# A change to a kernel

A Trainium2 kernel in raw Bass. Each change is traced through the code before it is run; then its result is given, and at the end why.

## The inputs

From the reference program:

~~~python
D_MODEL = 1024
BATCH = 1
SEQ = 256
DEPTH = 2
N_MEM = 256
N_MIXERS = 2
D_MIX = D_MODEL
ML_HEADS = 4
ML_HEAD_DIM = 192
ML_WIDTH = ML_HEADS * ML_HEAD_DIM
ML_CHUNK = 64
RG_WIDTH = 768
RG_BLOCKS = 8
RG_BLOCK_DIM = RG_WIDTH // RG_BLOCKS
RG_CONV = 4
RG_C = 8.0
XA_HEADS = 4
XA_HEAD_DIM = 64
XA_WIDTH = XA_HEADS * XA_HEAD_DIM
PEER_HEADS = 8
PEER_KEYS = 128
PEER_EXPERTS = PEER_KEYS * PEER_KEYS
PEER_HALF = 128
PEER_QDIM = 2 * PEER_HALF
PEER_TOPK = 16
PEER_TOK_BLOCK = 128
DN_ALPHA = (2 * DEPTH) ** 0.25
DN_BETA = (8 * DEPTH) ** -0.25
LN_EPS = 1e-5
N_A = (DEPTH + 1) // 2
N_B = DEPTH // 2
ML_IN = 4 * ML_WIDTH + 2 * ML_HEADS + XA_WIDTH
RG_IN = 2 * RG_WIDTH + XA_WIDTH
N_MIXERS_2 = 4
D_FF = 2816
EPS = 1e-6
S5_GROUP = 16
S5_GROUPS = D_MODEL // S5_GROUP
S5_STATE = 64
DT_MIN = 1e-3
DT_MAX = 1e-1
CONV_W = 31
GM_CHUNK = 128
GM_E = 2 * D_MODEL
GM_HEADS = 8
HEAD_DIM = 64
AT_HEADS = D_MODEL // HEAD_DIM
PATTERNS = ((128, 1), (512, 4), (2048, 16))
BLOCK = 128
def setup_inputs(seed=0):
    out = dict(first_inputs(seed))
    for name, value in second_inputs(seed + 1).items():
        if name != "x":
            out[name + "_2"] = value
    return out
def setup_inputs(seed=0):
    import zlib
    import numpy as np
    out = dict(_drawn_inputs(seed))
    spreads = {}
    factors = {'mlstm_norm_g': 8.0,
     'rglru_conv_b': 5.814,
     'rglru_b_a': 43.955,
     'rglru_b_x': 24.697,
     'peer_w_q': 5.595,
     'peer_subkeys': 5.583,
     'peer_u': 6.181,
     'peer_v': 5.592,
     's5_a_re_2': 200.0,
     's5_b_glu_2': 8.0,
     'cv_b_in_2': 8.0,
     'cv_dw_b_2': 5.117,
     'cv_ln_b_2': 8.0,
     'cv_b_out_2': 6.207,
     's5_a_im_2': 26.712,
     's5_log_dt_2': 28.576,
     's5_b_re_2': 37.168,
     's5_b_im_2': 36.848,
     's5_c_re_2': 37.264,
     's5_c_im_2': 37.32}
    for name, (base, spread) in spreads.items():
        noise = np.random.default_rng([zlib.crc32(name.encode()), seed]).standard_normal(out[name].shape)
        drawn = base * np.exp(spread * noise) if base else spread * noise
        out[name] = __import__('jax').numpy.asarray(drawn.astype(out[name].dtype))
    for name, factor in factors.items():
        out[name] = (out[name] * factor).astype(out[name].dtype)
    return out
~~~

## The kernel

This version passes the check below. Parts that the changes do not touch are left out, as marked.

~~~python
from contextlib import ExitStack
import numpy as np
import concourse.bass as bass
from concourse import mybir
ACT = mybir.ActivationFunctionType
ALU = mybir.AluOpType
AX = mybir.AxisListType.X
F32 = mybir.dt.float32
F32R = mybir.dt.float32r
U32 = mybir.dt.uint32
P = 128
S = 256
TT = S // P
D = 1024
KD = D // P
DEPTH = 2
ALPHA = (2 * DEPTH) ** 0.25
# ... lines 18 to 27 left out
PR_HEADS, PR_K = 8, 16
PR_KEYS = 128
# ... lines 30 to 36 left out
BANKS = 4
HI_SLOTS = 6
U_SLOTS = V_SLOTS = 8
# ... lines 40 to 42 left out
        self.who, self.found, self.n = who, found, 0
    def step(self, label=None):
        self.n += 1
        if label is not None:
            self.found[label] = (self.who, self.n)
        return 1
def weight_plan(A):
    plan = []
    def columns(name, w, c0, n, p=P):
        plan.append((name, w.rearrange("(k p) n -> p k n", p=p)[:, :, c0:c0 + n], p, w.shape[0] // p, n))
    def rows(name, w, r0, k, p=P):
        plan.append((name, w[r0:r0 + k * p, :].rearrange("(k p) n -> p k n", p=p), p, k, w.shape[1]))
    def mix_out(i, p_main, k_main):
        w = A["w_out"][i]
        for c in range(k_main // 2):
            rows(f"wout{i}.{c}", w, 2 * c * p_main, 2, p_main)
        rows(f"wout{i}.x", w, k_main * p_main, 2)
# ... lines 60 to 65 left out
    def ffn(l, s):
# ... lines 67 to 69 left out
        for c in range(FF_T // 2):
            rows(f"w2.{l}{s}.{c}", A["ffn_w2_2"][l, s // 2], 256 * c, 2)
# ... lines 72 to 84 left out
    plan.append(("r.a", A["rglru_w_a"][0].rearrange("g i j -> i g j"), RG_D, RG_B, RG_D))
    plan.append(("r.i", A["rglru_w_x"][0].rearrange("g i j -> i g j"), RG_D, RG_B, RG_D))
# ... lines 87 to 91 left out
    for l in range(DEPTH):
        ffn(l, 0)
        if l == 0:
# ... lines 95 to 98 left out
            for c in range(4):
                rows(f"s.out{c}", A["s5_w_out_2"][0], 256 * c, 2)
        else:
            for c in range(4):
                columns(f"c.a{c}", A["cv_w_in_2"][0], 256 * c, 256)
                columns(f"c.g{c}", A["cv_w_in_2"][0], D + 256 * c, 256)
            for c in range(4):
                rows(f"c.out{c}", A["cv_w_out_2"][0], 256 * c, 2)
        ffn(l, 2)
    return plan
def slots_of(names, slots, start, fixed=()):
    at, last, fills = start, {}, {}
    place = {}
    for name in names:
        if (name[:3] == "w1." or name in ("s.in0", "c.a0")) and at % 2:
            at += 1
        for first, slot in fixed:
            while name == first and at % slots != slot:
# ... lines 117 to 123 left out
def row_plan(A):
    g = [("mnorm", A["mlstm_norm_g"][0])]
    for i in range(DEPTH):
        g += [(f"ln1g{i}", A["ln1_g"][i]), (f"ln1b{i}", A["ln1_b"][i]), (f"ln2g{i}", A["ln2_g"][i]), (f"ln2b{i}", A["ln2_b"][i])]
    for l in range(DEPTH):
# ... lines 129 to 134 left out
COL_PRE, COL_D, COL_GLU, COL_BIN, COL_DWB, COL_LNG, COL_LNB = 0, 48, 56, 64, 80, 88, 96
COL_ROWS = 104
RG_CB, RG_BA, RG_BX, RG_LAM = 32, 40, 48, 56
def build(nc, A, out, known):
    found = {}
# ... lines 140 to 146 left out
    with ctx:
        base = {}
        def sb(name, shape, dt=F32):
            base[name] = -(-nc.sbuf_base // 32) * 32
            return ctx.enter_context(nc.sbuf_tensor(name, shape, dt))
        def over(name, which, at, *shape):
            return nc.alloc_sbuf_tensor_at(name, [P, *shape], F32R, offset=base[which] + 4 * at)
        names = (["pe_steps", "act_steps", "dve_steps", "pool_steps", "params", "tokens", "memory", "stored"]
                 + [f"weights{i}" for i in range(RING)] + [f"rows{i}" for i in range(ROWS)]
                 + [f"u_rows{i}" for i in range(U_SLOTS)] + [f"v_rows{i}" for i in range(V_SLOTS)]
                 + ["s5_b", "s5_c"])
        sems = {n: ctx.enter_context(nc.semaphore(n)) for n in names}
        pe_steps, act_steps, dve_steps, pool_steps, params, tokens, memory, stored, s5_b, s5_c = (
            sems[n] for n in ("pe_steps", "act_steps", "dve_steps", "pool_steps", "params", "tokens", "memory", "stored", "s5_b", "s5_c"))
        def by(label):
            who, n = known[label] if known is not None else ("pe_steps", 1)
            return sems[who], n
        def count_of(label):
            return by(label)[1]
# ... lines 166 to 171 left out
        x_tok = sb("x_tok", [P, TT, D])
        x_fm = sb("x_fm", [P, KD, S])
        mix_fm = sb("mix_fm", [P, RG_B + 2, S])
        rowb = sb("rowb", [P, ROWS, D])
        k_mem = sb("k_mem", [P, DEPTH, 2, S])
        v_mem = sb("v_mem", [P, DEPTH, TT, XA_W])
# ... lines 178 to 182 left out
        skT = sb("skT", [P, 2 * DEPTH, PR_KEYS])
        mask32 = sb("mask32", [P, 32])
        iota16 = sb("iota16", [P, PR_K])
        stat = sb("stat", [P, 64])
        arena = sb("arena", [P, ARENA])
        ps = ctx.enter_context(nc.psum_tensor("ps", [P, BANKS, 512], F32))
# ... lines 189 to 200 left out
        def x_tile(t, k):
            return x_tok[:, t, 128 * k:128 * k + 128]
        block = ctx.enter_context(nc.Block())
        TE = Steps("pe_steps", found)
        AC = Steps("act_steps", found)
        VE = Steps("dve_steps", found)
        PO = Steps("pool_steps", found)
        act, dve, pool, pe = nc.scalar, nc.vector, nc.gpsimd, nc.tensor
        engine_of = {"pe_steps": pe, "act_steps": act, "dve_steps": dve, "pool_steps": pool}
        tiles, tile_bank = [], {}
        def open_tile(name):
            i = len(tiles)
            if i >= BANKS:
                pe.wait_ge(*by("read " + tiles[i - BANKS]))
# ... lines 215 to 220 stand in the diff
        def chunk(name, e=None):
            _, _, p, k, n = chunks[chunk_at[name]]
            slot, fill, _ = ring_at[name]
            if e is not None:
                engine_of[e.who].wait_ge(sems[f"weights{slot}"], 16 * fill)
            return ring[0:p, slot, 0:k * n].rearrange("p (k n) -> p k n", k=k)
        def mm(o, l, r, first, last):
# ... lines 228 to 235 left out
        def act_split(name):
            slot, fill, _ = ring_at[name]
            last = hi_at[name][2]
            if last is not None:
                act.wait_ge(pe_steps, count_of("used " + last))
            act.wait_ge(sems[f"weights{slot}"], 16 * fill)
            act.copy(parts(name)[0], flat(name, ring, slot)).then_inc(act_steps, AC.step("hi " + name))
        def dve_split(name):
            slot, fill, _ = ring_at[name]
            hi, lo = parts(name)
            dve.wait_ge(act_steps, count_of("hi " + name))
            dve.wait_ge(sems[f"weights{slot}"], 16 * fill)
            dve.tensor_tensor(lo, flat(name, ring, slot), hi.bitcast(F32), ALU.subtract).then_inc(dve_steps, VE.step("lo " + name))
# ... lines 249 to 262 left out
        def row(name, e):
            i = rows_at[name]
            engine_of[e.who].wait_ge(sems[f"rows{i % ROWS}"], 16 * (i // ROWS + 1))
# ... lines 266 to 288 left out
        def release(name):
            found[f"used {name}"] = (TE.who, TE.n)
# ... lines 291 to 367 left out
        def act_attention_exps(i, p_of, heads):
            for h in heads:
                act.wait_ge(dve_steps, count_of(f"xmax{i}.{h}"))
                o = tile_of(AC, f"xs{i}.{h}")
                for t in range(TT):
                    act.activation(p_of(h)[:, t, :], o[:, 256 * t:256 * t + 256], ACT.Exp,
                                           bias=stat[:, 2 * h + t:2 * h + t + 1], scale=XA_DH ** -0.5,
# ... lines 375 to 378 left out
                o = tile_of(AC, f"xpT{i}.{h}")
                act.copy(pT_of(h).rearrange("p a b -> p (a b)"), o).then_inc(act_steps, AC.step(f"xpT{i}.{h} ready"))
                found[f"read xpT{i}.{h}"] = (AC.who, AC.n)
        def act_attention_out(i, m0):
            for pair in range(2):
                o = tile_of(AC, f"xo{i}.{pair}")
                act.copy(mix_fm[:, m0 + pair, :], o[:, 0:256]).then_inc(act_steps, AC.step(f"read xo{i}.{pair}"))
            found[f"xa{i} ready"] = (AC.who, AC.n)
# ... lines 387 to 392 stand in the diff
            for h in range(2):
                dve.bn_stats(ln_bn[:, t, h, :], x_tok[:, t, 512 * h:512 * h + 512]).then_inc(dve_steps, VE.step())
        def dve_ln_centred(t, g):
            dve.scalar_tensor_tensor(x_tok[:, t, :], x_tok[:, t, :], ln_ag[:, t, 0:1], row(g, VE), ALU.subtract, ALU.mult).then_inc(
                dve_steps, VE.step(f"row {g}"))
        def dve_ln_scaled(t, b, label):
            dve.scalar_tensor_tensor(x_tok[:, t, :], x_tok[:, t, :], ln_std[:, t:t + 1], row(b, VE), ALU.mult, ALU.add).then_inc(
                dve_steps, VE.step(label))
        def dve_mix_ln(i, t):
            g, b = f"ln1g{i}", f"ln1b{i}"
            dve.wait_ge(pe_steps, count_of(f"acc mix{i}.{t}"))
            dve_ln_sum(t)
# ... lines 405 to 410 left out
            dve.tensor_scalar(ln_std[:, t:t + 1], ln_ag[:, t, 1:2], LN_EPS, None, ALU.add).then_inc(dve_steps, VE.step(f"var mix{i}.{t}"))
            dve_ln_centred(t, g)
            dve.wait_ge(act_steps, count_of(f"std mix{i}.{t}"))
            dve.reciprocal(ln_std[:, t:t + 1], ln_std[:, t:t + 1]).then_inc(dve_steps, VE.step())
            dve.wait_ge(dve_steps, VE.n)
            dve_ln_scaled(t, b, f"x xp{i}.{t}")
            dve.wait_ge(dve_steps, VE.n)
            found[f"row {b}"] = (VE.who, VE.n)
# ... lines 419 to 426 stand in the diff
                dve_ln_stats(t)
                dve.wait_ge(dve_steps, VE.n)
                dve.bn_aggr(ln_ag[:, t, :], ln_bn[:, t, :, :].rearrange("p a b -> p (a b)")).then_inc(dve_steps, VE.step())
                dve.wait_ge(dve_steps, VE.n)
                dve.tensor_scalar(ln_std[:, t:t + 1], ln_ag[:, t, 1:2], LN_EPS, None, ALU.add).then_inc(dve_steps, VE.step(f"var peer{i}.{t}"))
            elif part == 2:
                dve_ln_centred(t, g)
            else:
# ... lines 435 to 441 left out
                found[f"x {('xrt', 'ffn00')[i]}.{t}"] = (VE.who, VE.n)
# ... lines 443 to 446 left out
        def x_transposed(name, e, out_of, scale=None, func=None):
            for c in range(KD // 2):
                who = (AC, VE)[c % 2]
                if who is not e:
                    continue
                o = tile_of(e, f"{name}.{c}")
                if scale is None:
                    dst = out_of[:, 2 * c:2 * c + 2, :].rearrange("p a b -> p (a b)")
                    ins = act.copy(dst, o) if e is AC else dve.tensor_copy(dst, o)
                    ins.then_inc(sems[e.who], e.step(f"read {name}.{c}"))
                else:
                    for k in range(2):
                        dst, sc = out_of[:, 2 * c + k, :], scale[:, 2 * c + k:2 * c + k + 1]
                        if e is AC:
                            ins = act.activation(dst, o[:, 256 * k:256 * k + 256], ACT.Copy, scale=sc)
                        else:
                            ins = dve.tensor_scalar(dst, o[:, 256 * k:256 * k + 256], sc, None, ALU.mult)
                        ins.then_inc(sems[e.who], e.step(f"read {name}.{c}"))
# ... lines 465 to 468 left out
        st_k = area(608, 2 * DEPTH, P)
        st_dt = area(1120, 2)
        st_d = area(1122, 32)
        mem_tok, mem_fm = area(2048, TT, D), area(23952, KD, S)
        def sp_inputs():
            nc.sync.dma_start(mem_tok, A["mem"][0].rearrange("(t p) d -> p t d", p=P)).then_inc(memory, landed("memory", "mem loaded"))
        def sp_weights():
            for i, (name, src, p, k, n) in enumerate(chunks):
                if i == 2:
                    nc.sync.dma_start(x_tok[:, :, :], A["x"][0].rearrange("(t p) d -> p t d", p=P)).then_inc(tokens, landed("tokens", "x loaded"))
                    nc.sync.wait_ge(memory, count_of("mem loaded"))
                slot, _, last = ring_at[name]
                if name in HELD:
                    nc.sync.wait_ge(pe_steps, count_of(f"v used {HELD[name]}"))
                if last is not None:
                    nc.sync.wait_ge(pe_steps, count_of("used " + last))
                nc.sync.dma_start(ring[0:p, slot, 0:k * n].rearrange("p (k n) -> p k n", k=k), src).then_inc(sems[f"weights{slot}"], landed(f"weights{slot}", f"chunk {name}"))
        HELD = {"r.x2": TT * PR_HEADS * PR_K - 10, "w1.00.1": 2 * TT * PR_HEADS * PR_K - 10}
# ... lines 487 to 529 left out
        def dve_setup():
# ... lines 531 to 538 left out
            dve.tensor_copy(iota16[:, :], iota_i[:, 0:PR_K]).then_inc(dve_steps, VE.step())
# ... lines 540 to 675 left out
        def act_mlstm():
# ... lines 677 to 680 left out
            act.activation(g_e[0:4, :], g_e[0:4, :], ACT.Exp, scale=-1.0).then_inc(act_steps, AC.step())
# ... lines 682 to 684 left out
            for c in (1, 3, 5):
# ... lines 686 to 688 left out
                if c == 1:
                    act.wait_ge(dve_steps, count_of("guard sum"))
                    act.activation(g_e[0:4, :], g_e[0:4, :], ACT.Exp, scale=-1.0).then_inc(act_steps, AC.step("gates done"))
# ... lines 692 to 722 left out
        def dve_mlstm():
# ... lines 724 to 755 left out
            def value_chunk(c):
                o = tile_of(VE, f"m.{6 + c}").rearrange("p (t n) -> p t n", t=TT)
                at = 256 * c
                while at < 256 * c + 256:
# ... lines 760 to 823 left out
        u_ring, v_ring = area(0, U_SLOTS, D), area(8192, V_SLOTS, D)
        qT = area(20480, 2, 2, S)
        sc = area(16384, TT, 2 * PR_HEADS * PR_KEYS)
        diag = area(23952, PR_K, P)
        def small(at, slots, *shape):
            n = int(np.prod(shape))
            return [area(at + n * s, *shape) for s in range(slots)]
        sv, si_u, si_f = small(21784, 2, 2, PR_K), small(21848, 2, 2, PR_K), small(21912, 2, 2, PR_K)
        cand, eq = small(21976, 1, PR_K, PR_K)[0], area(22232, 2 * PR_K, PR_K)
        fv, fi = small(22744, 2, PR_K), small(22776, 2, PR_K)
        ab_u, ab_f, ids = area(22808, 2, PR_K), area(22840, 2, PR_K), area(22872, 2, PR_K)
        ix = small(22904, 4, PR_K)
# ... lines 836 to 841 stand in the diff
                    ins = mm(o[:, 256 * (t - ts[0]) + 128 * half:256 * (t - ts[0]) + 128 * half + 128],
                             qT[:, h % 2, half, tokens_of(t)], skT[:, 2 * i + half, :], True, True)
            return ins
        def pe_head_of_tile(i, h, t):
            w = chunk(f"wq{i}.{h}", TE)
            wait_features(f"xp{i}", t)
            o = open_tile(f"pq{i}.{h}.{t}")
            for half in range(2):
# ... lines 850 to 855 left out
        def pe_peer(i):
# ... lines 857 to 871 left out
            for j in range(NJ):
                t = j // PR_HEADS
                if j == PR_HEADS:
                    pe.wait_ge(dve_steps, count_of(f"u used {PR_K * (NJ * i + j) - 1}"))
                for k in range(PR_K):
                    if j == 0 and k == 8:
                        query(2)
                        query_scores(2)
                    if j + 3 < PR_HEADS and k == (4 if j else 10):
                        query(j + 3)
                    if j + 3 < PR_HEADS and k == (10 if j else 14):
                        query_scores(j + 3)
# ... lines 884 to 903 stand in the diff
                act.wait_ge(dve_steps, count_of(f"nmax {i}.{j}"))
                act.activation(ex[b], fv[b], ACT.Exp, bias=nmx[b], accum_out=sm[b]).then_inc(act_steps, AC.step(f"ex {i}.{j}"))
            def read_head_of_tile(h, t):
                o = tile_of(AC, f"pq{i}.{h}.{t}")
                act.copy(qT[:, h, :, tokens_of(t)], o[:, 0:256].rearrange("p (a n) -> p a n", a=2)).then_inc(act_steps, AC.step(f"read pq{i}.{h}.{t}"))
                o = tile_of(AC, f"ps{i}.{h}.{t}")
                act.copy(sc[:, t, 256 * h:256 * h + 256], o[:, 0:256]).then_inc(act_steps, AC.step(f"read ps{i}.{h}.{t}"))
            for t in range(TT):
# ... lines 912 to 918 left out
                act_plain(f"xp{i}", t)
                for h in range(2 - t):
                    read_head_of_tile(h, t)
            def read_head(h):
                o = tile_of(AC, f"pq{i}.{h}")
                act.copy(qT[:, h % 2, :, :].rearrange("p a b -> p (a b)"), o).then_inc(act_steps, AC.step(f"read pq{i}.{h}"))
                o = tile_of(AC, f"ps{i}.{h}")
                act.copy(sc[:, :, 256 * h:256 * h + 256], o.rearrange("p (t n) -> p t n", t=TT)).then_inc(act_steps, AC.step(f"read ps{i}.{h}"))
            for j in range(NJ):
# ... lines 928 to 939 stand in the diff
                if j == 0:
                    read_head(2)
                    numerators(1)
                if j + 3 < PR_HEADS:
                    read_head(j + 3)
                    if j == 1:
                        read_head_of_tile(1, 1)
                    if j + 3 == PR_HEADS - 1:
# ... lines 948 to 953 stand in the diff
            dve.wait_ge(dve_steps, VE.n)
            dve.max_index(out_i[:, a], out_v[:, a], s).then_inc(dve_steps, VE.step())
            dve.wait_ge(dve_steps, VE.n)
            dve.match_replace(s, out_v[:, a], s, NEG).then_inc(dve_steps, VE.step())
            dve.wait_ge(dve_steps, VE.n)
            dve.max(out_v[:, b], s).then_inc(dve_steps, VE.step())
            dve.wait_ge(dve_steps, VE.n)
            dve.max_index(out_i[:, b], out_v[:, b], s).then_inc(dve_steps, VE.step())
            dve.wait_ge(dve_steps, VE.n)
        def dve_select(i, j):
            t, h, b = j // PR_HEADS, j % PR_HEADS, j % 2
# ... lines 965 to 968 left out
            for p in range(2):
                dve_topk(sv[b][:, p, :], si_u[b][:, p, :].bitcast(U32), sc[:, t, 256 * h + 128 * p:256 * h + 128 * p + 128])
            dve.tensor_scalar(si_f[b][:, 0, :], si_u[b][:, 0, :].bitcast(U32), float(PR_KEYS * i), None, ALU.add).then_inc(dve_steps, VE.step())
            dve.tensor_copy(si_f[b][:, 1, :], si_u[b][:, 1, :].bitcast(U32)).then_inc(dve_steps, VE.step())
            dve.tensor_tensor(cand, sv[b][:, 0, :].unsqueeze(2).to_broadcast([P, PR_K, PR_K]),
                                     sv[b][:, 1, :].unsqueeze(1).to_broadcast([P, PR_K, PR_K]), ALU.add).then_inc(dve_steps, VE.step())
# ... lines 975 to 984 left out
            dve.tensor_tensor(eq, ab_f.rearrange("p a b -> p (a b)").unsqueeze(2).to_broadcast([P, 2 * PR_K, PR_K]),
                                     iota16[:, :].unsqueeze(1).to_broadcast([P, 2 * PR_K, PR_K]), ALU.is_equal).then_inc(dve_steps, VE.step())
            dve.wait_ge(dve_steps, VE.n)
            eq4 = eq.rearrange("p (a b) c -> p a b c", a=2)
            dve.tensor_tensor(eq4, eq4, si_f[b].unsqueeze(2).to_broadcast([P, 2, PR_K, PR_K]), ALU.mult).then_inc(dve_steps, VE.step())
# ... lines 990 to 992 left out
            if j >= 4:
                dve.wait_ge(pe_steps, count_of(f"v used {PR_K * (NJ * i + j - 4) + PR_K - 1}"))
            dve.scalar_tensor_tensor(ix[j % 4].bitcast(U32), ids[:, 0, :], float(PR_KEYS), ids[:, 1, :], ALU.mult, ALU.add).then_inc(dve_steps, VE.step(f"ix {i}.{j}"))
# ... lines 996 to 998 left out
        def act_x_row(i, t):
# ... lines 1000 to 1003 left out
            for half in range(2):
                act.copy(x_row(t)[:, 512 * half:512 * half + 512], x_tok[:, t, 512 * half:512 * half + 512]).then_inc(act_steps, AC.step(f"x row {i}.{t}"))
        def dve_dots(i, j, k0, k1):
            t, b = j // PR_HEADS, j % 2
            if k0 == 0 and j >= 2:
                dve.wait_ge(act_steps, count_of(f"gelu {i}.{j - 2}"))
            if k0 == 0 and j % PR_HEADS == 0:
                dve.wait_ge(act_steps, count_of(f"x row {i}.{t}"))
            for k in range(k0, k1):
                g = PR_K * (NJ * i + j) + k
                dve.wait_ge(sems[f"u_rows{g % U_SLOTS}"], 16 * (g // U_SLOTS + 1))
                r = u_ring[:, g % U_SLOTS, :]
                dve.tensor_tensor_reduce(r, r, x_row(t), 1.0, 0.0, ALU.mult, ALU.add, dots[b][:, k:k + 1]).then_inc(dve_steps, VE.step(f"u used {g}"))
            found[f"dots {i}.{j}{coef_part(j, k1 - 1)[1]}"] = (VE.who, VE.n)
        def dve_coef(i, j, k=0):
            b = j % 2
            picks, part = coef_part(j, k)
            if k == 0:
                dve.wait_ge(act_steps, count_of(f"ex {i}.{j}"))
                dve.reciprocal(sm[b], sm[b]).then_inc(dve_steps, VE.step())
                dve.wait_ge(dve_steps, VE.n)
            dve.wait_ge(act_steps, count_of(f"gelu {i}.{j}{part}"))
            if j >= 2:
                dve.wait_ge(act_steps, count_of(f"diag {i}.{j - 2}.{PR_K - 1}"))
# ... lines 1028 to 1033 stand in the diff
            for j in range(NJ):
                if j == NJ - 1:
                    dve_coef(i, j - 1)
                dve_dots(i, j, 0, 2)
                if 0 < j < NJ - 1:
                    dve_coef(i, j - 1, 8 if j == 1 else 0)
                dve_dots(i, j, 2, 4)
                if PR_HEADS + 2 <= j < PR_HEADS + 5:
                    dve_peer_ln(i, 0, (0, 2, 3)[j - PR_HEADS - 2])
                dve_dots(i, j, 4, 8)
                if j in (0, NJ - 1):
                    dve_dots(i, j, 8, 10)
                    dve_coef(i, j)
                if j + 1 < NJ:
# ... lines 1048 to 1059 stand in the diff
        u_table, v_table = (A[n].rearrange("l e d -> (l e) d") for n in ("peer_u", "peer_v"))
        def pool_peer(i):
            def gather(j, k, ring_, sem_, slots, used, table):
                g = PR_K * (NJ * i + j) + k
                if g >= slots:
                    pool.wait_ge(*by(f"{used} used {g - slots}"))
                pool.indirect_dma_start(ring_[:, g % slots, :], None, table,
                                                  bass.IndirectOffsetOnAxis(ix[j % 4][:, k:k + 1].bitcast(U32), 0),
                                                  element_offset=0).then_inc(sems[f"{sem_}{g % slots}"], landed(f"{sem_}{g % slots}", f"{sem_} {g}"))
            def values(j, k):
# ... lines 1070 to 1073 left out
                at = PR_K * (j - 1) + k
                if j < NJ - 1:
                    return [at]
                if j == NJ - 1:
                    first = PR_K * (j - 1)
# ... lines 1079 to 1082 left out
            for j in range(NJ + 1):
                if j < NJ:
                    pool.wait_ge(dve_steps, count_of(f"ix {i}.{j}"))
                for k in range(PR_K):
                    if j < NJ:
                        gather(j, k, u_ring, "u_rows", U_SLOTS, "u", u_table)
                    for v in values(j, k):
                        gather(v // PR_K, v % PR_K, v_ring, "v_rows", V_SLOTS, "v", v_table)
# ... lines 1091 to 1094 left out
        def pe_rglru():
            for c in range(4):
                w = chunk(f"r.x{c}", TE)
                if c == 0:
                    pe_token_halves("xrt", "r.x0", lambda half: w[:, :, half * RG_D:half * RG_D + RG_D], RG_D)
# ... lines 1100 to 1124 left out
        def act_rglru():
            R = slice(0, RG_D)
            act.wait_ge(dve_steps, count_of("abs lam"))
            act.activation(sp_c[R, 1, :], sp_c[R, 1, :], ACT.Exp, scale=-1.0).then_inc(act_steps, AC.step())
# ... lines 1129 to 1136 left out
            for b in range(RG_B):
                act.activation(a_t[R, b, :], r_g[R, b, :], ACT.Exp, scale=sp_c[R, 2, b:b + 1]).then_inc(act_steps, AC.step())
                act.activation(th[R, b, :], r_g[R, b, :], ACT.Tanh, scale=sp_c[R, 3, b:b + 1]).then_inc(act_steps, AC.step())
# ... lines 1140 to 1142 left out
            act.activation(l1[R, :, :], l1[R, :, :], ACT.Exp, scale=-0.5).then_inc(act_steps, AC.step())
            act.wait_ge(act_steps, AC.n)
            act.activation(th[R, :, :], th[R, :, :], ACT.Sqrt, scale=2.0).then_inc(act_steps, AC.step("sqrt parts"))
# ... lines 1146 to 1194 left out
        hn = area(0, TT, D)
# ... lines 1196 to 1206 left out
        def acc_rows(t):
            return acc[:, 2 * t:2 * t + 2, :].rearrange("p a b -> p (a b)")
        def acc_half(t, half):
            return acc[:, 2 * t + half, :]
        def act_post(n, src, t, gain, ready, junk):
# ... lines 1212 to 1220 left out
            act.activation(psq[:, t:t + 1], psq[:, t:t + 1], ACT.Sqrt, scale=1.0 / (D * gain ** 2), bias=eps_of(gain)).then_inc(
                act_steps, AC.step(f"pstd {n}.{t}"))
        def dve_post(n, src, t, tmp, ready, last):
# ... lines 1224 to 1237 left out
            dve.scalar_tensor_tensor(x_tok[:, t, :], tmp[:, t, :], psq[:, t:t + 1], x_tok[:, t, :], ALU.mult, ALU.add).then_inc(
# ... lines 1239 to 1241 left out
        def act_square_mean(n, t, junk):
            act.wait_ge(dve_steps, count_of(f"x {n}.{t}"))
            act.wait_ge(act_steps, AC.n)
            act.activation(junk, x_tok[:, t, :], ACT.Square, accum_out=ssq[:, t:t + 1]).then_inc(act_steps, AC.step())
            act.wait_ge(act_steps, AC.n)
            act.wait_ge(dve_steps, count_of("eps"))
            act.activation(ssq[:, t:t + 1], ssq[:, t:t + 1], ACT.Sqrt, scale=1.0 / D, bias=eps_of(1.0)).then_inc(act_steps, AC.step(f"std {n}.{t}"))
# ... lines 1249 to 1268 left out
        def act_halves(n, t):
            for half in range(2):
                o = tile_of(AC, f"{n}t.{t}.{half}")
                for q in range(4):
                    m = 4 * half + q
                    act.activation(x_hi[:, m, tokens_of(t)], o[:, P * q:P * q + P], ACT.Copy, scale=pre_scale(n)[:, m:m + 1]).then_inc(
                        act_steps, AC.step(f"x hi {n}.{t}.{half}"))
# ... lines 1276 to 1284 left out
        def dve_normed(n, t):
            dve_root(n, t)
            dve.tensor_scalar(hn[:, t, :], x_tok[:, t, :], ssq[:, t:t + 1], None, ALU.mult).then_inc(dve_steps, VE.step(f"hn {n}.{t}"))
        def act_feature_half(n, t):
            o = tile_of(AC, f"{n}t.{t}.0")
            for q in range(4):
                act.activation(x_fm[:, q, tokens_of(t)], o[:, P * q:P * q + P], ACT.Copy, scale=pre_scale(n)[:, q:q + 1]).then_inc(
                    act_steps, AC.step(f"read {n}t.{t}.0"))
        def act_plain(n, t):
            for half in range(2):
                o = tile_of(AC, f"{n}t.{t}.{half}")
                act.copy(x_fm[:, 4 * half:4 * half + 4, tokens_of(t)], o.rearrange("p (k n) -> p k n", k=4)).then_inc(
                    act_steps, AC.step(f"read {n}t.{t}.{half}"))
# ... lines 1298 to 1305 left out
        def act_boundary(n, nxt, src, gain, ready, junk):
            act_post(n, src, 0, gain, ready, junk)
            if nxt[:3] == "ffn":
                names = ffn_chunks(nxt[3], nxt[4])
                act_square_mean(nxt, 0, junk)
                act_halves(nxt, 0)
                act_post(n, src, 1, gain, ready, junk)
                act_split(names[2])
                act_halves(nxt, 1)
                act_split(names[3])
                act_square_mean(nxt, 1, junk)
            elif nxt[:3] == "mid":
                act_square_mean(nxt, 0, junk)
                act_feature_half(nxt, 0)
                act_post(n, src, 1, gain, ready, junk)
                act_square_mean(nxt, 1, junk)
# ... lines 1322 to 1324 left out
        def dve_boundary(n, nxt, src, tmp, ready, first=None):
            for t in range(TT):
# ... lines 1327 to 1329 left out
                if nxt[:3] == "ffn":
                    names = ffn_chunks(nxt[3], nxt[4])
                    if t:
                        dve_split(names[2])
                    dve_halves(nxt, t)
                    if t:
                        dve_split(names[3])
# ... lines 1337 to 1343 left out
        tmp_f = area(0, TT, D)
        junk_f = area(2048, D)
        UNITS = [(c, t) for c in range(FF_T // 2) for t in range(TT)]
        def ffn_chunks(l, s):
            up = [f"{w}.{l}{s}.{c}" for c in range(FF_T // 2) for w in ("w1", "w3")]
            return up + [f"w2.{l}{s}.{c}" for c in range(FF_T // 2)]
        def pe_ffn(l, s, before, nxt, tail):
# ... lines 1351 to 1386 left out
            for c in range(whole):
                down(c, range(TT)).then_inc(pe_steps, TE.step(f"used w2.{l}{s}.{c}"))
# ... lines 1389 to 1394 left out
            for c in range(whole, FF_T // 2):
# ... lines 1396 to 1398 left out
                if c < FF_T // 2 - 1:
                    ins.then_inc(pe_steps, TE.step(f"used w2.{l}{s}.{c}"))
# ... lines 1401 to 1404 left out
        def act_ffn(l, s, nxt, after=()):
            n = f"ffn{l}{s}"
            names = ffn_chunks(l, s)
# ... lines 1408 to 1412 left out
            for i, (c, t) in enumerate(UNITS):
                if i < 2:
                    act_split(names[4 + i])
                elif i > 2:
                    act_split(names[3 + i])
# ... lines 1418 to 1422 left out
                act.activation(sg[:, i % 4, :], o[:, 0:256], ACT.Silu, scale=ssq[:, t:t + 1]).then_inc(act_steps, AC.step(f"silu {n}.{i}"))
# ... lines 1424 to 1427 left out
            for name in names[3 + len(UNITS):] + list(after):
                act_split(name)
            act_boundary(n, nxt, acc_half, 0.5, acc_ready(n), junk_f)
        def dve_ffn(l, s, nxt, after=()):
            n = f"ffn{l}{s}"
            names = ffn_chunks(l, s)
# ... lines 1434 to 1440 left out
            for i, (c, t) in enumerate(UNITS):
                if i < 2:
                    dve_split(names[4 + i])
                elif i > 2:
                    dve_split(names[3 + i])
# ... lines 1446 to 1456 left out
            for name in names[3 + len(UNITS):] + list(after):
                dve_split(name)
            dve_boundary(n, nxt, acc_half, tmp_f, acc_ready(n))
        def pe_out(n, names, lhs, nxt, ready, ready_second=None, lhs_split=None):
            n_all = sum(chunks[chunk_at[c]][3] for c in names)
            for t in range(TT):
# ... lines 1463 to 1465 left out
                for name in names:
# ... lines 1467 to 1480 left out
                    if t and name != names[-1]:
                        ins.then_inc(pe_steps, TE.step(f"used {name}"))
# ... lines 1483 to 1542 left out
        def pe_s5():
# ... lines 1544 to 1595 left out
            pe.wait_ge(dve_steps, count_of("acc ffn00 read"))
# ... lines 1597 to 1614 left out
            for c in range(4):
                if c:
                    glu.append(open_tile(f"s.g{c}"))
# ... lines 1618 to 1624 left out
        def u4_rows(e, c):
            o = tile_of(e, f"s.u{c}")
            for m in range(S5_L):
                for q in range(4):
# ... lines 1629 to 1631 left out
                    ins.then_inc(sems[e.who], e.step(f"read s.u{c}"))
# ... lines 1633 to 1661 left out
        def act_s5_whole(g):
            act.wait_ge(pool_steps, count_of(f"ang {g}"))
            act.activation(whole, ang, ACT.Copy, bias=ROUND).then_inc(act_steps, AC.step())
            act.wait_ge(act_steps, AC.n)
            act.activation(whole, whole, ACT.Copy, bias=-ROUND).then_inc(act_steps, AC.step(f"whole {g}"))
        def act_s5_cs(g):
# ... lines 1668 to 1671 left out
            act.activation(cs[:, b, 1, :, :], ang, ACT.Sin, scale=TWO_PI / 2).then_inc(act_steps, AC.step())
# ... lines 1673 to 1675 left out
            act.activation(cs[:, b, 0, :, :], cs[:, b, 1, :, :], ACT.Copy, scale=-2.0, bias=1.0).then_inc(act_steps, AC.step())
            act.wait_ge(act_steps, AC.n)
            act.activation(cs[:, b, 1, :, :], ang, ACT.Sin, scale=TWO_PI).then_inc(act_steps, AC.step(f"cs {g}"))
        def act_s5():
# ... lines 1680 to 1685 left out
            act.activation(s5v(V_SIN), s5v(V_ANG), ACT.Sin, scale=TWO_PI).then_inc(act_steps, AC.step())
            act.activation(s5v(V_COS), s5v(V_ANG), ACT.Sin, scale=TWO_PI / 2).then_inc(act_steps, AC.step("sines"))
            act_s5_whole(0)
            act_s5_cs(0)
            for part in range(2):
# ... lines 1691 to 1695 left out
                for m in range(0, KD, 4):
                    o = tile_of(AC, f"s.c{part}{m}").rearrange("p (j two h) -> p two j h", two=2, h=16)
                    for two in range(2):
                        r = slice(64 * two, 64 * two + 64)
                        act.activation(cpu[r, 0, part, 4 * m:4 * m + 16, :], o[r, two, :, :], ACT.Copy,
                                       scale=-1.0 if part else 1.0).then_inc(act_steps, AC.step(f"read s.c{part}{m}"))
# ... lines 1702 to 1738 left out
            act_split("s.out0")
            act_split("s.out1")
            for c in range(4):
# ... lines 1742 to 1745 left out
                if c in (1, 2):
                    act_split(f"s.out{c + 1}")
            for name in ffn_chunks(0, 2)[:2]:
                act_split(name)
            act_boundary(n, "ffn02", acc_half, 1.0, acc_ready(n), area(4096, D))
# ... lines 1751 to 1768 left out
        def pool_s5():
            pool.wait_ge(pe_steps, count_of("acc ffn00.1"))
# ... lines 1771 to 1809 left out
        def c_power(eng, E, k, t1, t2):
            states = near_states if E is VE else of_states
            eng.tensor_tensor(t1, cpu[:, 0, :, :, :], states(V_AR[k]), ALU.mult).then_inc(sems[E.who], E.step())
            eng.tensor_tensor(t2, cpu[:, 0, :, :, :], states(V_AI[k]), ALU.mult).then_inc(sems[E.who], E.step())
            eng.wait_ge(sems[E.who], E.n)
            eng.tensor_tensor(cpu[:, k, 0, :, :], t1[:, 0, :, :], t2[:, 1, :, :], ALU.add).then_inc(sems[E.who], E.step())
            eng.tensor_tensor(cpu[:, k, 1, :, :], t1[:, 1, :, :], t2[:, 0, :, :], ALU.subtract).then_inc(sems[E.who], E.step())
            eng.wait_ge(sems[E.who], E.n)
# ... lines 1818 to 1824 left out
        def dve_s5_params():
# ... lines 1826 to 1894 left out
            dve.wait_ge(dve_steps, count_of("acc ffn00 read"))
            dve.tensor_copy(acc[:, 3, 0:288], skT[:, :, :].rearrange("p a b -> p (a b)")[:, 224:512]).then_inc(dve_steps, VE.step())
            dve.wait_ge(dve_steps, VE.n)
        def dve_s5():
# ... lines 1899 to 1945 left out
            dve_split("s.out0")
            dve_split("s.out1")
            dve.wait_ge(pe_steps, count_of(f"s.y {S5_G - 1}"))
            for c in range(4):
# ... lines 1950 to 1955 left out
                if c in (1, 2):
                    dve_split(f"s.out{c + 1}")
            for name in ffn_chunks(0, 2)[:2]:
                dve_split(name)
            dve_boundary(n, "ffn02", acc_half, tmp_s5, acc_ready(n))
        tmp_s5 = area(11264, TT, D)
# ... lines 1962 to 1968 left out
        tmp_c = area(9600, TT, D)
# ... lines 1970 to 1981 left out
        def pe_conv():
            n = "mid11"
            for c in range(4):
# ... lines 1985 to 1987 left out
                for f in range(2):
                    if c == 0 and f == 0:
                        continue
# ... lines 1991 to 1999 left out
            for k in range(CV_TAPS):
                pe.wait_ge(act_steps, count_of(f"tap {k}"))
                mm(acc[:, 0, 0:S], c_diag[:, k % 15, :], z_pad[:, PE_TAP, k:k + S], k == 0, k == CV_TAPS - 1).then_inc(
                    pe_steps, TE.step(f"tap used {k}"))
# ... lines 2004 to 2022 left out
        def act_products(n_f, f, k0, k1):
            act.wait_ge(dve_steps, count_of(f"read c.{f}"))
            for k in range(k0, k1):
                i = CV_TAPS * n_f + k
                if i >= 8:
                    act.wait_ge(pool_steps, count_of(f"product used {i - 8}"))
                act.activation(c_prod[:, i % 8, :], z_pad[:, f, k:k + S], ACT.Copy, scale=tap_of(f, k)).then_inc(act_steps, AC.step(f"product {i}"))
        def pool_conv():
            for n_f, (f, taps_here) in enumerate(POOL_WORK):
                at = CV_TAPS * n_f
                for k in range(2):
                    to = c_odd_pool if k else c_acc[:, f, :]
                    pool.wait_ge(act_steps, count_of(f"product {at + k}"))
                    if k == 0:
                        pool.tensor_scalar(to, c_prod[:, (at + k) % 8, :], col[:, COL_DWB + f:COL_DWB + f + 1], None, ALU.add).then_inc(
                            pool_steps, PO.step(f"product used {at + k}"))
                    else:
                        pool.tensor_copy(to, c_prod[:, (at + k) % 8, :]).then_inc(pool_steps, PO.step(f"product used {at + k}"))
                for k in range(2, taps_here):
# ... lines 2042 to 2044 left out
                    pool.tensor_tensor(to, to, c_prod[:, (at + k) % 8, :], ALU.add).then_inc(pool_steps, PO.step(f"product used {at + k}"))
# ... lines 2046 to 2049 left out
        def act_conv():
            n = "mid11"
            act.wait_ge(pe_steps, count_of("acc ffn10.1"))
            for k in range(15):
                act.activation(c_diag[:, k, :], ident[:, :], ACT.Copy, scale=tap_of(PE_TAP, k)).then_inc(act_steps, AC.step(f"tap {k}"))
# ... lines 2055 to 2063 left out
            for k in range(15, CV_TAPS):
                act_products(len(POOL_TAPS), SHARED, min(k - 15, POOL_SHARE), min(k - 14, POOL_SHARE))
                act.wait_ge(pe_steps, count_of(f"tap used {k - 15}"))
                act.activation(c_diag[:, k % 15, :], ident[:, :], ACT.Copy, scale=tap_of(PE_TAP, k)).then_inc(act_steps, AC.step(f"tap {k}"))
            act_products(len(POOL_TAPS), SHARED, CV_TAPS - 15, POOL_SHARE)
            act.wait_ge(pe_steps, count_of(f"tap used {CV_TAPS - 1}"))
# ... lines 2070 to 2081 left out
            for t in range(TT):
                for k in range(KD):
                    act.wait_ge(dve_steps, count_of(f"normed c{t}.{k // 4}"))
                    act.activation(c_tile(t)[:, k, :], c_tile(t)[:, k, :], ACT.Silu, bias=col[:, COL_LNB + k:COL_LNB + k + 1],
                                   scale=col[:, COL_LNG + k:COL_LNG + k + 1]).then_inc(act_steps, AC.step(f"c silu {t}.{k}"))
            for name in ffn_chunks(1, 2)[:2]:
                act_split(name)
            act_boundary(n, "ffn12", out_half, 1.0, lambda t: f"c out {t}", c_sq[:, 0:4, :].rearrange("p a b -> p (a b)"))
        def dve_conv():
            n = "mid11"
            dve.memset(z_pad[:, :, 0:CP], 0.0).then_inc(dve_steps, VE.step())
            dve.memset(ones_d, 1.0 / D).then_inc(dve_steps, VE.step())
# ... lines 2094 to 2156 left out
            for name in ffn_chunks(1, 2)[:2]:
                dve_split(name)
            def out_rows(t):
                dve.wait_ge(pe_steps, count_of(f"acc {n}.{t}"))
                dve.tensor_tensor(tmp_c[:, t, :], acc_rows(t), row("cvbout", VE), ALU.add).then_inc(dve_steps, VE.step(f"c out {t}"))
                dve.wait_ge(dve_steps, VE.n)
                found["row cvbout"] = (VE.who, VE.n)
            dve_boundary(n, "ffn12", out_half, area(0, TT, D), lambda t: f"c out {t}", out_rows)
        def out_half(t, half):
            return tmp_c[:, t, 512 * half:512 * half + 512]
        def pool_rows(a, b):
            plan = row_plan(A)
            for i in range(a, b):
# ... lines 2170 to 2173 left out
                pool.dma_start(rowb[:, i % ROWS, 0:w], src.partition_broadcast(P)).then_inc(sems[f"rows{i % ROWS}"], landed(f"rows{i % ROWS}", f"row loaded {name}"))
        @block.tensor
        def _(_):
# ... lines 2177 to 2184 left out
            for i in range(DEPTH):
# ... lines 2186 to 2195 left out
        def _(_):
            act_param_loads()
            x_transposed("mem", AC, mem_fm)
            act_memory_keys(0)
            act_memory_values(0)
            x_transposed("x0", AC, x_fm)
            for i in range(DEPTH):
                if i == 0:
                    act_mlstm()
                else:
                    act_plain("xrt", 1)
# ... lines 2207 to 2219 stand in the diff
                act_split(name)
            act_halves("ffn00", 1)
            act_square_mean("ffn00", 1, junk_f)
            act_ffn(0, 0, "mid01")
            act_s5()
            act_ffn(0, 2, "ffn10", ffn_chunks(1, 0)[:2])
            act_ffn(1, 0, "mid11")
            act_conv()
            act_ffn(1, 2, "end")
        @block.vector
        def _(_):
# ... lines 2231 to 2233 left out
            for i in range(DEPTH):
# ... lines 2235 to 2239 left out
            dve_halves("ffn00", 1)
            for name in ffn_chunks(0, 0)[2:4]:
                dve_split(name)
            dve_root("ffn00", 1)
            dve_ffn(0, 0, "mid01")
            dve_s5()
            dve_ffn(0, 2, "ffn10", ffn_chunks(1, 0)[:2])
# ... lines 2247 to 2264 left out
        def _(sync):
            sp_inputs()
            sp_weights()
            for t in range(TT):
                sync.wait_ge(dve_steps, count_of(f"x end.{t}"))
                sync.dma_start(out[0, P * t:P * t + P, :], x_tok[:, t, :]).then_inc(stored, landed("stored", "stored"))
# ... lines 2271 to 2278 left out
def kernel(**inputs):
    import concourse.bacc as bacc
    from concourse.bass_utils import run_bass_kernel_spmd
    def program(known):
        nc = bacc.Bacc("TRN2", target_bir_lowering=False, num_devices=1)
        A = {n: nc.dram_tensor(f"in_{n}", inputs[n].shape, F32, kind="ExternalInput").ap() for n in _INS}
        out = nc.dram_tensor("out", (1, S, D), F32, kind="ExternalOutput").ap()
# ... lines 2286 to 2291 left out
~~~

## The check

Each version is built for the chip and then run in the instruction-level simulator with its race detector on. The run must end, and the outputs must be finite and agree with the reference within bounds. A version can fail by a data race, a semaphore race, a deadlock, NaN or inf, wrong values, a read of memory that it has not written, or a refusal by the build. The simulator fills memory that was never written with NaN and refuses most reads of bytes that still belong to an earlier tile. The race detector takes semaphore waits and drains, with what follows from them, as order. Queue order serves between TensorE's matmuls and transposes, except in the row-tile case below; on another engine it does not order a compute instruction's write after an earlier compute instruction's read, whatever the distance. It also counts as data races, when nothing orders them, two engines on one PSUM bank and 32-partition quadrant, reads included; two matmuls from different row tiles of one tiling mode into one bank and quadrant; and two Pool instructions in which different Q7 cores both read or both write the same 16 partitions, the cores being counted from each operand's start partition. A wait on an engine's compute instruction covers its earlier compute instructions. Most reads of SBUF or PSUM bytes last written under another tensor's name are refused, padding included.

## Change 1, to the kernel above

~~~diff
--- before.py
+++ after.py
@@ -215,6 +215,11 @@
             tiles.append(name)
             tile_bank[name] = i % BANKS
             return ps[:, i % BANKS, :]
+        def past_token_rows(i):
+            while len(tiles) % BANKS != 2:
+                name = f"token rows {i}.{len(tiles) % BANKS}"
+                tile_bank[name] = len(tiles) % BANKS
+                tiles.append(name)
         def tile_of(e, name):
             engine_of[e.who].wait_ge(pe_steps, count_of("tile " + name))
             return ps[:, tile_bank[name], :]
@@ -387,6 +392,8 @@
         x_hi, x_lo = over("x_hi", "x_fm", 0, KD, S), over("x_lo", "mix_fm", 0, KD, S)
         ln_bn, ln_ag, ln_std = (stat[:, 0:24].rearrange("p (t a b) -> p t a b", t=2, a=2),
                                 stat[:, 24:28].rearrange("p (t b) -> p t b", t=2), stat[:, 28:30])
+        def dve_ln_joined(t):
+            dve.tensor_tensor(x_tok[:, t, :], x_tok[:, t, :], acc_rows(t), ALU.add).then_inc(dve_steps, VE.step())
         def dve_ln_sum(t):
             dve.scalar_tensor_tensor(x_tok[:, t, :], x_tok[:, t, :], ALPHA, acc_rows(t), ALU.mult, ALU.add).then_inc(dve_steps, VE.step())
         def dve_ln_stats(t):
@@ -419,8 +426,11 @@
         def dve_peer_ln(i, t, part):
             g, b = f"ln2g{i}", f"ln2b{i}"
             if part == 0:
-                dve.wait_ge(pe_steps, count_of(f"v used {PR_K * (NJ * i + PR_HEADS * (t + 1)) - 1}"))
-                dve_ln_sum(t)
+                dve.wait_ge(pe_steps, count_of(f"v summed {i}.{t}"))
+                if t:
+                    dve_ln_joined(t)
+                else:
+                    dve_ln_sum(t)
                 dve.wait_ge(dve_steps, VE.n)
                 found[f"acc peer{i} read"] = (VE.who, VE.n)
             elif part == 1:
@@ -836,6 +846,9 @@
         ex, dots, gel, coef = small(22968, 2, PR_K), small(23000, 2, PR_K), small(23032, 2, PR_K), small(23064, 2, PR_K)
         nmx, sm = small(23096, 2, 1), small(23098, 2, 1)
         NJ = TT * PR_HEADS
+        DVE_FROM = 12
+        def on_dve(j, k):
+            return j == NJ - 1 and k >= DVE_FROM
         def scores(i, o, h, ts):
             for t in ts:
                 for half in range(2):
@@ -884,20 +897,33 @@
                     if j == 1 and k == 12:
                         pe_head_of_tile(i, 1, 1)
                         release(f"wq{i}.1")
-                    if j == NJ - 1 and k == 10:
+                    if j == NJ - 1 and k == 0:
+                        past_token_rows(i)
                         pe_tokens(("xrt", "ffn00")[i], 0)
+                    if on_dve(j, k):
+                        continue
                     g = PR_K * (NJ * i + j) + k
                     pe.wait_ge(act_steps, count_of(f"diag {i}.{j}.{k}"))
                     pe.wait_ge(sems[f"v_rows{g % V_SLOTS}"], 16 * (g // V_SLOTS + 1))
                     for half in range(2):
                         ins = mm(acc[:, 2 * t + half, :], diag[:, k, :], v_ring[:, g % V_SLOTS, 512 * half:512 * half + 512],
-                                 j % PR_HEADS == 0 and k == 0, j % PR_HEADS == PR_HEADS - 1 and k == PR_K - 1)
+                                 j % PR_HEADS == 0 and k == 0, (j, k) in ((PR_HEADS - 1, PR_K - 1), (NJ - 1, DVE_FROM - 1)))
                     ins.then_inc(pe_steps, TE.step(f"v used {g}"))
+                    found[f"v summed {i}.{t}"] = (TE.who, TE.n)
             found[f"acc peer{i}"] = (TE.who, TE.n)
         def coef_part(j, k):
             if 0 < j < NJ - 1:
                 return slice(0, PR_K), ""
             return (slice(0, 8), " first") if k < 8 else (slice(8, PR_K), "")
+        def act_first_tile(i):
+            if i == 0:
+                act_plain("xrt", 0)
+            else:
+                act_halves("ffn00", 0)
+                act.wait_ge(dve_steps, count_of(f"ix {i}.{NJ - 1}"))
+                for name in ffn_chunks(0, 0)[:2]:
+                    act_split(name)
+                act_square_mean("ffn00", 0, sc[:, 0, 0:D])
         def act_peer(i):
             def numerators(j):
                 b = j % 2
@@ -928,12 +954,18 @@
                 b = j % 2
                 for k in range(PR_K):
                     picks, part = coef_part(j, k)
+                    if j == NJ - 1 and k == 8:
+                        act_first_tile(i)
                     if k == picks.start:
                         act.wait_ge(dve_steps, count_of(f"dots {i}.{j}{part}"))
                         act.activation(gel[b][:, picks], dots[b][:, picks], ACT.Gelu).then_inc(act_steps, AC.step(f"gelu {i}.{j}{part}"))
                         act.wait_ge(dve_steps, count_of(f"coef {i}.{j}{part}"))
                         if j == PR_HEADS + 2:
                             act_sqrt(f"peer{i}.0", ln_std[:, 0:1])
+                    if j == NJ - 1 and k == 8:
+                        act_first_tile(i)
+                    if on_dve(j, k):
+                        continue
                     if j:
                         act.wait_ge(pe_steps, count_of(f"v used {PR_K * (NJ * i + j - 1) + k}"))
                     act.activation(diag[:, k, :], ident[:, :], ACT.Copy, scale=coef[b][:, k:k + 1]).then_inc(act_steps, AC.step(f"diag {i}.{j}.{k}"))
@@ -948,6 +980,8 @@
                         act_x_row(i, 1)
                 if j + 2 < NJ:
                     numerators(j + 2)
+                if j == NJ - 4:
+                    act.activation(x_tok[:, 1, :], x_tok[:, 1, :], ACT.Copy, scale=ALPHA).then_inc(act_steps, AC.step(f"x scaled {i}"))
         def dve_topk(out_v, out_i, s):
             a, b = slice(0, 8), slice(8, 16)
             dve.max(out_v[:, a], s).then_inc(dve_steps, VE.step())
@@ -1028,6 +1062,15 @@
             dve.scalar_tensor_tensor(coef[b][:, picks], ex[b][:, picks], sm[b], gel[b][:, picks], ALU.mult, ALU.mult).then_inc(
                 dve_steps, VE.step(f"coef {i}.{j}{part}"))
             dve.wait_ge(dve_steps, VE.n)
+        def dve_value_rows(i):
+            j = NJ - 1
+            dve.wait_ge(act_steps, count_of(f"x scaled {i}"))
+            for k in range(DVE_FROM, PR_K):
+                g = PR_K * (NJ * i + j) + k
+                dve.wait_ge(sems[f"v_rows{g % V_SLOTS}"], 16 * (g // V_SLOTS + 1))
+                dve.scalar_tensor_tensor(x_tok[:, 1, :], v_ring[:, g % V_SLOTS, :], coef[j % 2][:, k:k + 1], x_tok[:, 1, :],
+                                         ALU.mult, ALU.add).then_inc(dve_steps, VE.step(f"v used {g}"))
+                dve.wait_ge(dve_steps, VE.n)
         def dve_peer(i):
             dve_select(i, 0)
             dve_mix_ln(i, 1)
@@ -1048,12 +1091,21 @@
                     dve_select(i, j + 1)
                 if j == PR_HEADS + 2:
                     dve_peer_ln(i, 0, 1)
-                dve_dots(i, j, 10 if j in (0, NJ - 1) else 8, PR_K)
-            dve_coef(i, NJ - 1, 8)
+                dve_dots(i, j, 10 if j in (0, NJ - 1) else 8, 12 if j == NJ - 1 else PR_K)
             if i == DEPTH - 1:
                 dve_halves("ffn00", 0)
-                for name in ffn_chunks(0, 0)[:2]:
-                    dve_split(name)
+            dve_dots(i, NJ - 1, 12, 13)
+            if i == DEPTH - 1:
+                dve_split(ffn_chunks(0, 0)[0])
+            dve_dots(i, NJ - 1, 13, 14)
+            if i == DEPTH - 1:
+                dve_split(ffn_chunks(0, 0)[1])
+            dve_dots(i, NJ - 1, 14, PR_K)
+            for bank in range(BANKS):
+                found[f"read token rows {i}.{bank}"] = (VE.who, VE.n)
+            dve_coef(i, NJ - 1, 8)
+            dve_value_rows(i)
+            if i == DEPTH - 1:
                 dve_root("ffn00", 0)
             for part in range(4):
                 dve_peer_ln(i, 1, part)
@@ -2207,13 +2259,6 @@
                     act_rglru()
                 act_sqrt(f"mix{i}.0", ln_std[:, 0:1])
                 act_peer(i)
-                if i == 0:
-                    act_plain("xrt", 0)
-                else:
-                    act_square_mean("ffn00", 0, junk_f)
-                    act_halves("ffn00", 0)
-                    for name in ffn_chunks(0, 0)[:2]:
-                        act_split(name)
                 act_sqrt(f"peer{i}.1", ln_std[:, 1:2])
             act.wait_ge(pe_steps, count_of("acc peer1"))
             for name in ffn_chunks(0, 0)[2:4]:
~~~

### Trace

1. Hunks in diff order.
 - `past_token_rows(i)`: appends placeholder tiles until `len(tiles) % 4 == 2`; touches `tile_bank` only.
 - `dve_ln_joined(t)`: DVE add of `acc_rows(t)` (PSUM) onto `x_tok[:, t, :]`.
 - `dve_peer_ln` part 0: waits `v summed`; t=1 joins, t=0 sums.
 - `DVE_FROM = 12`, `on_dve`: picks 12..15 of j=15.
 - `pe_peer`: tokens of tile 0 move to j=15, k=0; picks 12..15 skipped; last flag at k=11; new label `v summed`.
 - `act_first_tile(i)`: plain copies (i=0), or halves, splits of `ffn_chunks(0, 0)[:2]` and square mean (i=1).
 - `act_peer`: two insertions of `act_first_tile(i)`, a skip of diag 12..15, and `x scaled` at j=12.
 - `dve_value_rows`: DVE multiply-adds of four `v_ring` rows into `x_tok[:, 1, :]`.
 - `dve_peer`: halves placed before dot 12, splits between dots 12, 13 and 14..15; placeholder reads recorded; coef after that.
 - main ACT body: the old block after `act_peer(i)` removed.

2. `past_token_rows`: does `pe_tokens` wait on a placeholder? Its tiles, if two, take banks 2 and 3, and `open_tile` waits for `tiles[i - BANKS]`. A start at residue 0, 1 or 2 puts placeholders only in banks 0 and 1, so the waits name real tiles. A start at residue 3 would place one in bank 3, whose read is recorded late on DVE. The number of tiles opened before is in left-out lines; this stays open and is not used.

3. PE picks. At j=15, k=0..11 wait for `diag i.15.k` and issue; k=12..15 `continue`. The last flag goes to (7, 15) and (15, 11), the true ends of both groups. `v summed i.1` ends at g = 16·(16i+15)+11, `v summed i.0` at j=7, k=15. `HELD` asks for `v used` 246 and 502, which are j=15, k=6 for i=0 and i=1: still PE steps. The ACT wait `v used {PR_K * (NJ * i + j - 1) + k}` reaches at most j=14: also PE. `dve_select` asks for j−4 ≤ 11. The gather uses `*by(...)`, so it takes DVE's semaphore where DVE records the label. This closes.

4. `x scaled`: ACT rewrites `x_tok[:, 1, :]` at j=12, after its own `act_x_row(i, 1)` within the loop. The first DVE use of the scaled rows is in `dve_value_rows`, behind `dve.wait_ge(act_steps, count_of(f"x scaled {i}"))`. Each of the four DVE additions is followed by `dve.wait_ge(dve_steps, VE.n)`, so the chain on x_tok is ordered; the Trainium skill says queue order does not make a same-engine read-after-write on VectorE safe, and this wait supplies the order. Operands: SBUF v row and x_tok, one [P, 1] scalar. `dve_ln_joined` has one PSUM input, which the PSUM page of the Trainium skill allows. This closes.

5. ACT loop at j=15. `coef_part(15, 8)` gives `slice(8, 16), ""`, so `picks.start` is 8 at k=8. At k=8 the sequence is:
 - `if j == NJ - 1 and k == 8: act_first_tile(i)` (first call);
 - wait `dots i.15`, the gelu, wait `coef i.15`;
 - `if j == NJ - 1 and k == 8: act_first_tile(i)` (second call);
 - diag 8..11, then skips.
The function therefore runs twice. Is the second run only repeated work?

6. Labels. `step` does `self.found[label] = (self.who, self.n)`, so a repeated label keeps the later count. `count_of` reads `known`, filled from a completed tracing. Every wait on a label issued inside `act_first_tile` thus names the second call's count.

7. i=0. The second call repeats `act_plain("xrt", 0)`: the same PSUM tiles copied to the same `x_fm` columns. `tile_of` waits for PE's `tile` labels, already met. PE's reuse of those banks waits for the later `read xrtt.0.*`, hence after both copies. The two x_fm writes on ACT are ordered: the gelu follows the first copies, DVE's coef waits on the gelu, and ACT waits on coef before the second copies. In the printed DVE body for i=0, dots 12..15, coef and value rows do not wait on these copies. PE at j=15 after its tokens waits only on diag and v_rows. The i=0 pass goes through, merely doing extra work.

8. i=1. DVE order at j=15: dots 10..11, `dve_halves("ffn00", 0)`, dot 12, `dve_split(ffn_chunks(0, 0)[0])`, dot 13, `dve_split(ffn_chunks(0, 0)[1])`, dots 14..15, then `dve_coef(1, 15, 8)`. The first name is `w1.00.0`. `dve_split` starts with `dve.wait_ge(act_steps, count_of("hi " + name))`. ACT issues `hi w1.00.0` in both calls through `act_split(name)`, and by step 6 the awaited count is that of the second call.

9. What must precede the second call? ACT waits `dots 1.15` first. That label is recorded by `found[f"dots {i}.{j}{coef_part(j, k1 - 1)[1]}"]` with part `""`; the calls ending at 10, 12, 13, 14 and 16 all write it, and the last, `dve_dots(1, 15, 14, 16)`, wins. It stands after both splits on DVE. ACT then also waits `coef 1.15`, later still.
 So ACT stands at `dots 1.15`, needing dots 14..15; DVE stands at or before the split of `w1.00.0`, needing ACT's second `hi w1.00.0`, which is queued behind that wait. Could the first call's increments suffice? act_steps rises by one per step and the target is the second call's number, larger by the first call's remainder, the gelu and the second call's earlier steps. No other engine raises act_steps. The cycle closes on every schedule.
 `dve_halves` is in left-out lines and may stop DVE even earlier for the same cause; the printed split is enough.

10. Remaining places. The square mean's junk `sc[:, 0, 0:D]` is overwritten after `ix 1.15`, so the last selection has finished with it. In `act_first_tile` a single call placed before the gelu would depend only on PE tokens, weights, `ix 1.15`, `x ffn00.0` and the early `eps`; the repeat is what binds it to coef. The removed main-body block is replaced by these calls, so its labels still exist. At i=0 no race was found in the value rows, whose `v_rows` waits are per slot with 16·(g // 8 + 1).

11. Weighing: the cycle of steps 8 and 9 is certain on every schedule, in the second peer layer; the bank residue of step 2 is only possible, and it would also stall. No earlier data fault was found in the i=0 pass. The forecast is that the run stops with ACT and DVE waiting on each other.

Verdict before the run: it deadlocks (chance of passing: 3 in 100).

### Result

The version deadlocked.

~~~text
DeadlockException: Deadlock detected!
simulate(): machine quiescent with 10 timeline(s) still parked — deadlock:
  Core 0: DVE waits for ACT, ACT waits for DVE.
  Core 0: DVE is stuck at I-15339 (TensorScalarPtr, kernel.py:1334): act_steps (Sem101) is 754 and must be >= 759. ACT I-10187 (Activation, kernel.py:961) would add 1, but ACT is stuck at it; 837 more instructions would add to it.
  Core 0: ACT is stuck at I-10187 (Activation, kernel.py:961): dve_steps (Sem102) is 1666 and must be >= 1680. DVE I-15339 (TensorScalarPtr, kernel.py:1334) would add 1, but DVE is stuck at it; 863 more instructions would add to it.
  Core 0: PL is stuck at I-21510 (DMACopy, kernel.py:2226): dve_steps (Sem102) is 1666 and must be >= 1692. DVE I-15339 (TensorScalarPtr, kernel.py:1334) would add 1, but DVE is stuck at it; 863 more instructions would add to it.
  Core 0: SP is stuck at I-22070 (DMACopy, kernel.py:495): pe_steps (Sem100) is 647 and must be >= 655. PE I-3502 (Matmult, kernel.py:233) would add 1, but comes 2 instructions after I-3500, where PE is stuck; 353 more instructions would add to it.
  Core 0: PE is stuck at I-3500 (EventSemaphore, just before kernel.py:233): a
~~~

## Trying a fix

Steps 8 and 9 found this. ACT's gelu (line 961) at 754 would give 755; the second call's four first-half copies reach DVE's 759. ACT's 1680 is 1666 plus six printed dot and split steps and, likely, eight in `dve_halves`. The repeated `act_first_tile(i)` is the fault.

~~~diff
--- before.py
+++ after.py
@@ -963,6 +963,4 @@
                         if j == PR_HEADS + 2:
                             act_sqrt(f"peer{i}.0", ln_std[:, 0:1])
-                    if j == NJ - 1 and k == 8:
-                        act_first_tile(i)
                     if on_dve(j, k):
                         continue
~~~

With one call, ahead of the gelu, every `x hi`, `hi` and `std` label names an increment that ACT issues before it waits for `dots 1.15`. ACT had already finished that call when it stopped, so its own needs are met. Step and tile counts shift consistently on retracing. The remaining risk is a race in the tail after layer 1, or an arena reuse hidden by the stall; neither is evident in the printed lines. Chance of passing: 86 in 100.

The patched version passed the check.

The run confirms that one call, ahead of the gelu, lets the kernel end with no race or deadlock and with outputs in bounds; it was not run on a chip. The patch cures the fault and gives up only a repeat. The forecast's "every `x hi`, `hi` and `std` label" is too wide: `act_halves("ffn00", 1)` comes after `act_peer`. The `dve_halves` count guesses at left-out lines.

## Why change 1 failed

A wait for a count is met only if the increments up to it can be issued without the waiter. `step` keeps the last count for a label, so a block issued twice moves its labels to the later copy. Before the change the block stood once, after `act_peer(i)`, and DVE's halves and splits stood after its last `dve_coef`. Such a wait cannot be met on a chip either, so it would hang there too (not run); the Trainium skill's page on debugging hangs names unsatisfiable waits as a usual cause.

The trace in hindsight. Steps 5, 6 and 9 decided it. Step 9 proves the cycle with the split of `w1.00.0`; the message stops DVE earlier, at a TensorScalarPtr, as the step allowed when it said `dve_halves` "may stop DVE even earlier". That body is left out.

Step 2's doubt about the bank residue rested on left-out lines. ACT completed the first call in both layers, so the token tiles were opened and the placeholders did not stall them for good. The patched version keeps those lines and passed. Step 7's reading of i = 0 is borne out: the failing run got through to i = 1.

To carry over. When a change moves a labelled block of instructions, check that it is issued once, or that the later copy can be issued without the waiter: where a table keeps the last count for a label, a second copy moves every wait on it to the later copy, which may stand behind a wait on the waiter itself.
